# A change to a kernel

A Trainium2 kernel in raw Bass. Each change is traced through the code before it is run; then its result is given, and at the end why.

## The inputs

From the reference program:

~~~python
D_MODEL = 1024
BATCH = 1
SEQ = 256
DEPTH = 2
GRID_W = 64
CTX_LEN = 256
HEAD_DIM = 64
NORM_EPS = 1e-6
POOL_WIDTH = D_MODEL // 4
POOL_WINDOWS = (2, 4, 8, 16)
POOL_GROUP = POOL_WIDTH // 4
GLA_WIDTH = D_MODEL // 4
GLA_DK = 64
GLA_DV = 64
GLA_HEADS = GLA_WIDTH // GLA_DV
GLA_GATE_RANK = 16
GLA_GATE_NORM = 16.0
GLA_CHUNK = 64
ATTN_WIDTH = D_MODEL // 2
ATTN_Q_HEADS = ATTN_WIDTH // HEAD_DIM
ATTN_KV_HEADS = ATTN_Q_HEADS // 4
ATTN_KV_WIDTH = ATTN_KV_HEADS * HEAD_DIM
Q_BLOCK = 128
ROPE_THETA = 10000.0
MLP_HIDDEN = 4 * D_MODEL
IN_SIZES = (POOL_WIDTH,
            GLA_HEADS * GLA_DK, GLA_HEADS * GLA_DK,
            GLA_WIDTH, GLA_WIDTH,
            GLA_GATE_RANK, GLA_GATE_RANK,
            ATTN_WIDTH, ATTN_KV_WIDTH, ATTN_KV_WIDTH)
IN_WIDTH = sum(IN_SIZES)
MIX_WIDTH = POOL_WIDTH + GLA_WIDTH + ATTN_WIDTH
FOX_HEADS = 4
FOX_HEAD_DIM = 64
MOBA_HEADS = 4
MOBA_HEAD_DIM = 64
MOBA_BLOCK = 256
MOBA_TOPK = 3
MOBA_Q_CHUNK = 32
MLA_HEADS = 8
def setup_inputs(seed=0):
    out = dict(first_inputs(seed))
    for name, value in second_inputs(seed + 1).items():
        if name != "x":
            out[name + "_2"] = value
    return out
def setup_inputs(seed=0):
    import zlib
    import numpy as np
    out = dict(_drawn_inputs(seed))
    spreads = {}
    factors = {'g_mix': 3.351,
     's_pool': 3.046,
     'b_gate': 8.0,
     'g_gla': 8.0,
     'g_q': 8.0,
     'g_k': 8.0,
     'g_q_lat_2': 4.394}
    for name, (base, spread) in spreads.items():
        noise = np.random.default_rng([zlib.crc32(name.encode()), seed]).standard_normal(out[name].shape)
        drawn = base * np.exp(spread * noise) if base else spread * noise
        out[name] = __import__('jax').numpy.asarray(drawn.astype(out[name].dtype))
    for name, factor in factors.items():
        out[name] = (out[name] * factor).astype(out[name].dtype)
    return out
~~~

## The kernel

This version passes the check below. Parts that the changes do not touch are left out, as marked.

~~~python
import math
import numpy as np
import concourse.bass as bass
from concourse import mybir
from contextlib import ExitStack
D = 1024
P = 128
KT = D // P
L = 2
S = 256
TS = S // P
MODC = 512
# ... lines 13 to 37 left out
    at, out = 0, {}
# ... lines 39 to 47 left out
    at = sum(BATCHES[:b])
# ... lines 49 to 58 left out
    def take(m):
        got = mods[:m]
        del mods[:m]
        return got
# ... lines 63 to 81 left out
    at, out = [0] * NSLOT, {}
# ... lines 83 to 88 left out
def in1_jobs(l):
    out = []
    for c, (c0, c1) in enumerate(CH1):
        for t in range(4):
# ... lines 93 to 95 left out
            out.append((c, t, lo, hi, "s" if (l, len(out)) == (1, 1) else "va"[len(out) % 2]))
# ... lines 97 to 104 left out
def pairs1(l):
    return [(2 * s + q, hp, 256 * s) for s in range(2 if l < L - 1 else 1) for q in range(TS) for hp in range(4)]
# ... lines 107 to 122 left out
STEPS2 = [(kind, part[0], part[1]) for kind in ("fox", "moba")
# ... lines 124 to 127 left out
SCALE2 = {"fox": 1.0, "moba": 0.125, "mla": 96.0 ** -0.5}
# ... lines 129 to 134 left out
def trunks(nc, a, out):
# ... lines 136 to 139 left out
    X_AXIS = mybir.AxisListType.X
    ctx = ExitStack()
    with ctx:
# ... lines 143 to 150 left out
        actT_r = nc.alloc_sbuf_tensor_at("actT_r", [P, KT, 512], f32r, offset=base)
        ring_r = nc.alloc_sbuf_tensor_at("ring_r", [P, NSLOT, SLOT], f32r, offset=base + 4 * KT * 512)
        arena_r = nc.alloc_sbuf_tensor_at("arena_r", [P, ARENA], f32r, offset=base + 4 * (KT * 512 + NSLOT * SLOT))
        X = sb("X", [P, 4, D])
        params = sb("params", [P, 3972])
# ... lines 156 to 171 left out
        sqq = params[:, 3008:3520].rearrange("p (a n) -> p a n", a=2)
        sqk = params[:, 3520:3648]
        rot = [params[:, 3648 + 160 * i:3808 + 160 * i].rearrange("p (h f) -> p h f", f=16) for i in range(2)]
# ... lines 175 to 189 left out
        def carve(start, *shape, buf=arena):
            n = int(np.prod(shape))
            v = buf[:, start:start + n]
            assert start + n <= ARENA, (start, shape)
            if len(shape) == 2:
                v = v.rearrange("p (a b) -> p a b", a=shape[0])
            elif len(shape) == 3:
                v = v.rearrange("p (a b c) -> p a b c", a=shape[0], b=shape[1])
            return v
        xn = carve(0, 4, D)
        u = carve(0, 4, AV)
        V1 = carve(4 * AV, 4, P)
        M = carve(8320, KT, 512)
        mT = carve(8320 + 6 * 512, 2, 512)
        gate1 = t5
        bT = zspare[:, :].rearrange("p (j n) -> p j n", j=4)
        def mixer_views(l):
            own = SPLITS.index(("out1", l, 1)) % 2
            at, rest_at = WHI + SLOT * own, WHI + SLOT * (1 - own)
            qi = [carve(rest_at + 3072, 4, P), carve(at + 2560, 4, P)]
            return (carve(at, 4, 2, P), carve(at + 1024, 4, 2, P), carve(rest_at, 4, 512), carve(at + 2048, 4, P), qi,
                    carve(rest_at, 4, 512), carve(rest_at + 2048, 4, 256), carve(rest_at + 3584, 4, 32),
                    carve(rest_at + 3712, 16), carve(rest_at + 3728, 2, P))
        VIEWS1 = [mixer_views(l) for l in range(L)]
        def features(t):
            at, by = (AQ, 256) if t % 2 == 0 else (GK, 512)
            rows = u[:, :, at:at + 2 * by].rearrange("p f (d x) -> p f d x", d=2)[:, :, :, 0:256]
            return rows[:, 0:2], *[rows[:, f].rearrange("p d (h n) -> p d h n", h=2) for f in range(4)]
# ... lines 218 to 220 left out
        hid_hi = carve(0, 4, KT, P, buf=arena_r)
        hid_lo, hid_lo_r = carve(4096, 4, KT, P), carve(4096, 4, KT, P, buf=arena_r)
        act_lo, act_lo_r = carve(8320, KT, 512), carve(8320, KT, 512, buf=arena_r)
        act2_lo, act2_lo_r = actT[:, :, S:2 * S], actT_r[:, :, S:2 * S]
        tmpx = params[:, 0:1024].rearrange("p (a n) -> p a n", a=2)
        y2 = params[:, 0:2048].rearrange("p (t n) -> p t n", t=2)
        lat = carve(0, 2, LAT)
        cqT = carve(840, 2, S)
# ... lines 229 to 235 stand in the diff
        qfT = carve(5136, 4, S)
        kfT = carve(6160, 4, S)
        SP = carve(7184, 2, 512)
        ql = carve(8208, 2, 768)
        kc = carve(9744, 2, 768)
# ... lines 241 to 248 stand in the diff
        ggcol = cols[:, 92:108].rearrange("p (l k) -> p l k", l=2)
        diag2 = params[:, 2560:3328].rearrange("p (a n) -> p a n", a=6)
        sq2a = actT[:, 5, :]
        small2 = params[:, PAR2_SMALL_AT:PAR2_SMALL_AT + 388]
        mix_hi2 = [carve(8208, 4, S, buf=arena_r), carve(0, 4, S, buf=arena_r)]
        mix_lo2 = [carve(9232, 4, S, buf=arena_r), carve(1024, 4, S, buf=arena_r)]
        hid2_hi = carve(0, 22, S, buf=arena_r)
        hid2_lo, hid2_lo_r = carve(5632, 22, S), carve(5632, 22, S, buf=arena_r)
        sg2 = params[:, 2048:2560].rearrange("p (a n) -> p a n", a=2)
        junk2 = params[:, 2560:3072]
        bank = [ctx.enter_context(nc.psum_tensor(f"bank{i}", [P, 512], f32)) for i in range(5)]
        twin = ctx.enter_context(nc.psum_tensor("twin", [P, 2, 512], f32))
# ... lines 261 to 263 left out
        names = """cons_in slot_read par_in ga_in m_filled t5_stored t5_in out_stored
            v_filled v_emptied a_filled a_emptied s_filled s_emptied g_filled g_emptied v_step a_step
# ... lines 266 to 269 left out
        (cons_in, slot_read, par_in, ga_in, m_filled, t5_stored, t5_in, out_stored,
         v_filled, v_emptied, a_filled, a_emptied, s_filled, s_emptied, g_filled, g_emptied, v_step, a_step,
# ... lines 272 to 306 left out
        def par(at, name):
            s, n = at[name]
            return params[:, s:s + n]
        def par1(name):
            return par(p1at, name)
        def par2(name):
            s, n = p2at[name]
            s += PAR2_SMALL_AT - PAR2_BIG if s >= PAR2_BIG else 0
            return params[:, s:s + n]
# ... lines 316 to 335 left out
        gf = params[:, 1024:2048]
        mark = {}
# ... lines 338 to 340 left out
        def updates(kind, l):
            if kind == "par1":
                return sum(2 * len(tiles1(i)) for i in range(l))
            return updates("par1", L) + TS + 2 * TS * l
        block = ctx.enter_context(nc.Block())
        @block.sync
        def _(sp):
# ... lines 348 to 350 left out
            for key in LOADS:
                kind, l, c = key
                if kind == "par1":
                    if l > 0:
                        sp.wait_ge(x_ready, updates(kind, l))
                    sp.dma_start(params[:, 0:p1n], a["par1"][l]).then_inc(par_in, 16)
# ... lines 357 to 361 left out
                if kind == "par2b":
# ... lines 363 to 365 left out
                    sp.dma_start(params[:, 0:PAR2_BIG], a["par2"][l, :, 0:PAR2_BIG]).then_inc(par_in, 16)
# ... lines 367 to 408 left out
            for t in range(TS):
                sp.wait_ge(x_ready, updates("par2", L) - TS + 1 + t)
                sp.dma_start(out[0, t * P:(t + 1) * P, :], X[:, t, :]).then_inc(out_stored, 16)
            sp.wait_ge(out_stored, 16 * TS)
        @block.tensor
        def _(pe):
# ... lines 415 to 419 left out
            def take(r):
                banks, filled, emptied = rings[r]
                if k[r] >= len(banks):
                    pe.wait_ge(emptied, k[r] - len(banks) + 1)
                k[r] += 1
                return banks[(k[r] - 1) % len(banks)], filled
# ... lines 426 to 443 left out
            def through():
                k["unread"] += k["open"]
                k["open"] = 0
            def weights(key):
                through()
                pe.wait_ge(w_ready, SPLITS.index(key) + 1)
                k["open"] = 1
                return upper(key), lower(key)
# ... lines 452 to 455 left out
            def linear(out_, lhs, rhs, inc, order=range(KT), mixed=False, between=None):
                for i in order:
                    if between and i in INSIDE:
                        between(i)
                    if mixed:
                        pe.wait_ge(act_ready, nth(act_ready))
                    if k["turned"]:
                        who = actp_ready if i % 2 else act_ready
                        pe.wait_ge(who, nth(who))
                        k["turned"] -= 1
                    three(out_, lhs(i), rhs(i), i == order[0], i == order[-1], inc if i == order[-1] else None)
# ... lines 467 to 510 left out
                turn(tiles, "va", lambda ft, t: normal(n)[:, t, ft * P:(ft + 1) * P])
                k["turned"] = KT
            def done(r, n):
                pe.wait_ge(rings[r][2], n)
# ... lines 515 to 681 left out
            def mixer1(l):
# ... lines 683 to 687 left out
                done("s", k["s"])
                done("g", k["g"])
                at1["p"] = k["p"]
                done("a", mark["qT", l, 1])
                done("v", mark["qT", l, 3])
# ... lines 693 to 722 left out
                done("p", k["p"])
            def layer1(l):
# ... lines 725 to 729 left out
                for j, (c, t, lo, hi, r) in enumerate(in1_jobs(l)):
                    if l > 0 and j == 2:
                        normed([2, 3], 2 * l)
                    if c != last_c:
                        last_c, w = c, weights(("in1", l, c))
                    b, filled = take(r)
                    linear(b[:, 0:hi - lo], lambda i: [x[:, i, t * P:(t + 1) * P] for x in (actT_r, act_lo_r)],
# ... lines 737 to 741 left out
                through()
# ... lines 743 to 745 left out
                for half in range(2):
                    w = weights(("out1", l, half))
                    for t in tiles1(l):
                        b, filled = take("v")
                        linear(b[:, :], lambda i: [x[:, i, t * P:(t + 1) * P] for x in (actT_r, act_lo_r)],
# ... lines 751 to 755 left out
                if l == 0:
                    k["turned"] = KT
                    w = weights(("up1", 0, 0))
                    open_ = [take("s") for _ in range(2)]
                    def one_half(m, s, inc):
                        c = slice(S * s, S * s + S)
                        linear(open_[m][0][:, c], lambda i: [x[:, i, m * P:(m + 1) * P] for x in w],
                               lambda i: [x[:, i, c] for x in (actT_r, act_lo_r)], inc)
# ... lines 764 to 769 left out
                for q in range(4):
                    for c in (2 * q, 2 * q + 1):
                        if (l, c) != (0, 0):
                            w = weights(("up1", l, c))
                        for m in range(4):
# ... lines 775 to 779 left out
                            b, filled = take("va"[m % 2])
                            linear(b[:, 0:n], lambda i: [x[:, i, m * P:(m + 1) * P] for x in w],
                                   lambda i: [x[:, i, 0:n] for x in (actT_r, act_lo_r)], filled)
# ... lines 783 to 786 left out
                    for half in range(2):
                        w = weights(("down1", l, 2 * q + half))
# ... lines 789 to 799 left out
                through()
            def layer2(l):
                normed([0, 1], 2 * (L + l))
                def project(c, t):
                    c0, c1 = CH2[c]
                    if t == 0:
                        mark["w2"] = weights(("in2", l, c))
                    w = mark["w2"]
                    b, filled = take("va"[t])
                    linear(b[:, 0:c1 - c0], lambda i: [x[:, i, t * P:(t + 1) * P] for x in (actT_r, act2_lo_r)],
                           lambda i: [x[:, i, :] for x in w], filled)
                    mark["in2", l, c, t] = k["va"[t]]
                    if t == TS - 1:
                        through()
                def turned_heads(src, tok, rows, hp, r):
                    b, filled = take(r)
                    for e in range(2):
                        for t in range(TS):
                            tr(b[0:rows, S * e + t * P:S * e + (t + 1) * P], src(t, 2 * hp + e),
                               filled if e == 1 and t == 1 else None)
                    mark[tok, l, r, hp] = k[r]
                def scores(j):
                    kind, hs, q = STEPS2[j]
                    n = P * (q + 1)
                    for hp in sorted({h // 2 for h in hs}):
                        for r in "va":
                            done(r, mark[kind, l, r, hp])
                    b, filled = take("s")
                    for e, h in enumerate(hs):
# ... lines 829 to 835 stand in the diff
                def weights_turned(j):
                    pe.wait_ge(p2_ready, nth(p2_ready))
                    b, filled = take("a")
                    for c in range(4):
                        tr(b[:, c * P:(c + 1) * P], SP[:, j % 2, c * P:(c + 1) * P], filled if c == 3 else None)
                    mark["PT2", l, j] = k["a"]
                def values(j):
                    kind, hs, q = STEPS2[j]
                    done("a", mark["PT2", l, j])
                    b, filled = take("v")
                    for e, h in enumerate(hs):
                        v_ = vv[:, :, h, :] if kind == "mla" else vfm[:, :, h + 4 * (kind == "moba"), :]
# ... lines 848 to 850 left out
                def pair_turned(pr):
                    b, filled = take("v")
                    for i in range(2):
                        ft = 2 * pr + i
                        for t in range(TS):
# ... lines 856 to 864 left out
                for c in range(2):
                    for t in range(TS):
                        project(c, t)
# ... lines 868 to 874 left out
                for i in range(2):
                    for t in range(TS):
                        tr(b[:, S * i + t * P:S * i + (t + 1) * P], lat[:, t, CQ + i * P:CQ + (i + 1) * P],
                           filled if i == 1 and t == 1 else None)
                b, filled = take("v")
# ... lines 880 to 887 stand in the diff
                    for src, r in ((qa, "v"), (ka, "a")):
                        turned_heads(lambda t, h: src[:, 4 * t + h, :], "fox", 66, hp, r)
                pe.wait_ge(par_in, nth(par_in, 16))
                done("v", mark["lat", l])
                wq = par2("w_uq").rearrange("p (k n) -> p k n", k=2)
                wkv = par2("w_ukv")
                for t in range(TS):
# ... lines 895 to 897 left out
                                 lambda i: wq[:, i, 384 * n:384 * (n + 1)], filled, 2)
                    for n in range(2):
                        b, filled = take("a")
                        mm(b[:, :], ckvT[:, t * P:(t + 1) * P], wkv[:, 512 * n:512 * (n + 1)], inc=filled)
                mark["kv", l] = k["a"]
# ... lines 903 to 913 stand in the diff
                weights_turned(1)
                scores(2)
                scores(3)
                project(3, 1)
                done("v", mark["in2", l, 3, 0])
                done("a", mark["in2", l, 3, 1])
                for j in range(AHEAD, len(STEPS2) + AHEAD):
# ... lines 921 to 926 left out
                    if j == AHEAD:
                        pe.wait_ge(heads_ready, nth(heads_ready))
                        done("a", mark["kv", l])
                    if j in (AHEAD, AHEAD + 1):
                        for hp in (2 * (j - AHEAD), 2 * (j - AHEAD) + 1):
                            for src, r in ((ql, "v"), (kc, "a")):
                                turned_heads(lambda t, h: src[:, t, 96 * h:96 * h + 96], "mla", 96, hp, r)
# ... lines 934 to 947 left out
                done("v", mark["mix2", l, 2])
                w = weights(("out2", l, 0))
                banks = [take("v") for t in range(TS)]
# ... lines 951 to 958 left out
                done("a", mark["mix2", l, 3])
# ... lines 960 to 963 left out
                w = weights(("out2", l, 1))
                for t in range(TS):
                    b, filled = take("v")
                    linear(b[:, :], mixed(t), lambda i: [x[:, i, :] for x in w], filled)
                mark["y", l, 1] = k["v"]
                normed([0, 1], 2 * (L + l) + 1)
                for c in range(F2 // 256):
                    w = weights(("up2", l, c))
                    for m in range(2):
                        b, filled = take("s")
                        for g in range(2):
                            linear(b[:, S * g:S * (g + 1)],
                                   lambda i: [x[:, i, S * g + m * P:S * g + (m + 1) * P] for x in w],
                                   lambda i: [x[:, i, 0:S] for x in (actT_r, act2_lo_r)], filled if g == 1 else None)
                for half in range(2):
                    banks = [take("v") for t in range(TS)]
                    mark["y", l, 2 + half] = k["v"]
                    for c, (k0, k1) in enumerate(HC2):
                        w = weights(("down2", l, 3 * half + c))
# ... lines 983 to 990 left out
                through()
# ... lines 992 to 1008 left out
        def _(dve):
# ... lines 1010 to 1012 left out
            def step(ins, signal=v_step):
                ins.then_inc(signal, 1)
                dve.wait_ge(signal, nth(signal))
            def filled(r="v"):
                banks, s = {"v": (VB, v_filled), "s": (SB, s_filled), "g": (GB, g_filled)}[r]
                n = nth(s)
                dve.wait_ge(s, n)
                return banks[(n - 1) % len(banks)]
            def emptied(ins, r="v"):
                ins.then_inc(v_emptied if r == "v" else s_emptied, 1)
# ... lines 1023 to 1036 left out
            def mod_columns(b):
# ... lines 1038 to 1042 left out
                for vec in range(2):
                    step(tt(modc[:, b % 2, 0:n, :, vec], src[:, 0:n, :, vec], of, ALU.add),
                         v_emptied if vec == 1 else v_step)
# ... lines 1046 to 1059 left out
            def norm_tile(t, n):
                dve.wait_ge(sq_ready, nth(sq_ready))
                rstd([(t, 1, D)])
                step(v.tensor_scalar(normal(n)[:, t, :], X[:, t, :], rs[:, t:t + 1], None, ALU.mult), xn_ready)
# ... lines 1064 to 1142 left out
            def beside_in1(l, j):
# ... lines 1144 to 1160 left out
                if t in tiles1(l):
                    dve.wait_ge(a_emptied, mark["job", l, j - 1][1])
# ... lines 1163 to 1173 left out
            def heads(l):
# ... lines 1175 to 1181 left out
                dve.wait_ge(a_emptied, mark["qT", l, 1])
            def decays(l, tiles):
                ke4 = VIEWS1[l][2]
                for t in tiles:
                    dve.wait_ge(a_emptied, mark["dec", l, t])
# ... lines 1187 to 1205 left out
            def differences(l, t):
                dve.wait_ge(a_emptied, mark["bT", l, t])
# ... lines 1208 to 1284 left out
            def mixer1(l):
# ... lines 1286 to 1292 left out
                for i in range(n + 1):
                    if i + 1 < n:
                        largest1(l, i + 1)
                    for t in tiles:
                        w = WEIGHTED1[l][t]
                        if i == w:
                            if t == 0:
                                dve.wait_ge(a_emptied, mark["gT", l])
# ... lines 1301 to 1354 left out
            def layer1(l):
# ... lines 1356 to 1359 left out
                for j, (c, t, lo, hi, r) in enumerate(in1_jobs(l)):
# ... lines 1361 to 1368 left out
                    if r == "v":
# ... lines 1370 to 1374 left out
                        step(v.tensor_copy(u[:, t, c0 + lo:c0 + hi], b[:, 0:hi - lo]), v_emptied)
# ... lines 1376 to 1404 left out
                tiles = slice(0, len(tiles1(l)))
                for q in range(4):
                    for c in (2 * q, 2 * q + 1):
                        if l > 0:
                            split(after(("up1", l, c)))
                        for m in range(4):
# ... lines 1411 to 1414 left out
                            if m % 2 == 0 and (l, c, m) != (0, 0, 0):
                                b = filled()
                                step(v.tensor_scalar(low, b[:, 0:n].rearrange("p (t n) -> p t n", n=P), 0.0, None,
                                                     ALU.max), v_emptied)
# ... lines 1419 to 1446 left out
            def final_sum(t):
                dve.wait_ge(rstd_ready, nth(rstd_ready))
                step(v.scalar_tensor_tensor(out=X[:, t, :], in0=X[:, t, :], scalar=rs[:, t:t + 1], in1=gf,
                                            op0=ALU.mult, op1=ALU.mult), x_ready)
            def scaled(t, n):
                dve.wait_ge(rstd_ready, nth(rstd_ready))
                step(v.tensor_scalar(normal(n)[:, t, :], X[:, t, :], rs[:, t:t + 1], None, ALU.mult), xn_ready)
            def last_norms():
                c = slice(MODC, D)
                for t in range(TS):
                    b = filled()
                    step(tt(tmpx[:, t, :], b[:, :], GA[:, t // 2, c], ALU.mult), v_emptied)
                    step(tt(X[:, t, c], X[:, t, c], tmpx[:, t, :], ALU.add), x_ready)
# ... lines 1460 to 1472 left out
            def residual2(keys, behind):
                dve.wait_ge(ga_in, nth(ga_in, 32))
                for half in range(2):
                    c = slice(half * MODC, (half + 1) * MODC)
# ... lines 1477 to 1481 left out
                    for t in range(TS):
# ... lines 1483 to 1491 left out
                        step(tt(y2[:, t, c], b[:, :], GA[:, 0, c], ALU.mult), v_emptied)
                        if half == 1:
                            dve.wait_ge(rstd_ready, nth(rstd_ready))
                            step(v.scalar_tensor_tensor(out=X[:, t, :], in0=y2[:, t, :], scalar=rs[:, t:t + 1],
                                                        in1=X[:, t, :], op0=ALU.mult, op1=ALU.add), x_ready)
                for t in range(TS):
                    behind(t)
            def layer2(l):
                turned([0, 1], act2_lo, act2_lo_r)
# ... lines 1501 to 1503 left out
                step(v.tensor_copy(lat[:, 0, :], b[:, 0:LAT]), v_emptied)
                dve.wait_ge(a_emptied, mark["in2", l, 0, 1])
# ... lines 1506 to 1509 left out
                for t in range(TS):
# ... lines 1511 to 1516 left out
                for t in range(TS):
                    for i, (c0, c1, g) in enumerate(((CQ, CKV, "g_q_lat"), (CKV, KR, "g_kv_lat"))):
                        x = lat[:, t, c0:c1]
                        step(v.scalar_tensor_tensor(out=x, in0=x, scalar=rs[:, 2 * i + t:2 * i + t + 1],
                                                    in1=par2(g), op0=ALU.mult, op1=ALU.mult),
                             lat_ready if t == 1 and i == 1 else v_step)
                split(after(("in2", l, 1)))
                dve.wait_ge(flog_ready, nth(flog_ready))
                step(tt(lf[:, :, :], lf[:, :, :], lft[:, :, :], ALU.subtract), lf_ready)
                b = filled()
# ... lines 1527 to 1532 stand in the diff
                step(v.tensor_scalar(ka[:, :, 64:65], bc(b[:, 0:8], 2, 1), -1.0, None, ALU.mult))
                step(v.tensor_copy(qa[:, :, 65:66], bc(b[:, 0:8], 2, 1)), g_emptied)
                step(v.memset(vfm[:, :, :, 64:65], 1.0))
                step(v.memset(vv[:, :, :, 64:65], 1.0), qa_ready)
                b = filled()
                step(v.tensor_copy(cqT[:, :, :], b[:, :].rearrange("p (k n) -> p k n", k=2)), v_emptied)
# ... lines 1539 to 1546 stand in the diff
                                       b[0:rows, :].rearrange("p (h n) -> p h n", h=2)), v_emptied)
                table = const("rope2").rearrange("p (t c f) -> p t c f", t=2, c=2)
                t1 = lat[:, 0, 0:128].rearrange("p (h f) -> p h f", f=16)
                t2 = lat[:, 0, 128:256].rearrange("p (h f) -> p h f", f=16)
                def positions(t):
# ... lines 1552 to 1558 left out
                    step(v.tensor_copy(k8[:, :, 64:96], bc(kr, 1, 8)), heads_ready if t == 1 else v_step)
                def largest(j):
# ... lines 1561 to 1563 left out
                    if q == 0:
                        mask = t5[:, :, P:S] if kind == "moba" else bc(const("causal")[:, P:S], 1, 4)
# ... lines 1566 to 1568 left out
                    else:
                        for e, h in enumerate(hs):
                            mask = t5[:, h, :] if kind == "moba" else const("causal")
                            step(v.tensor_tensor_reduce(out=SP[:, j % 2, S * e:S * e + S], in0=b[:, S * e:S * e + S],
                                                        in1=mask, scale=1.0, scalar=-3.0e38, op0=ALU.add, op1=ALU.max,
                                                        accum_out=mx[:, at + e:at + e + 1]),
                                 s_emptied if e == 1 else v_step)
                    step(v.tensor_scalar(nm[:, at:at + len(hs)], mx[:, at:at + len(hs)], -SCALE2[kind], None, ALU.mult),
                         nm_ready)
                def weighted_sums(j):
                    kind, hs, q = STEPS2[j]
                    n = len(hs)
                    c0 = {"fox": 0, "moba": 256, "mla": 512}[kind] + 64 * hs[0]
# ... lines 1582 to 1585 left out
                    step(tt(o, x[:, :, 0:64], bc(rinv[:, 0:n], 2, 64), ALU.mult), v_emptied)
                def group_scales(at, n):
                    dve.wait_ge(rstd_ready, nth(rstd_ready))
                    for i in range(at, at + n):
                        step(v.tensor_scalar(diag2[:, i, :], ident, rs[:, i:i + 1], None, ALU.mult),
                             mixt_ready if i == at + n - 1 else v_step)
# ... lines 1592 to 1600 left out
                def rest_latents(t, b, signal):
                    dve.wait_ge(mixh_ready, nth(mixh_ready))
                    for i in range(4):
                        ins = rest2(4 + i, slice(t * P, (t + 1) * P), b[:, i * P:(i + 1) * P])
# ... lines 1605 to 1608 left out
                for hp in range(2):
                    turned_heads(qfT, 66, hp)
                for t in range(TS):
                    for n in range(2):
                        b = filled()
                        step(v.tensor_copy(ql[:, t, 384 * n:384 * n + 384], b[:, 0:384]), v_emptied)
# ... lines 1615 to 1622 stand in the diff
                    step(tt(t5[:, :, :], t5[:, :, :], bc(const("causal"), 1, 4), ALU.add))
                dve.wait_ge(a_emptied, mark["kv", l])
                positions(1)
                b = filled()
                step(v.tensor_copy(vfm[:, 0, :, 0:64], b[:, :].rearrange("p (h c) -> p h c", c=64)), v_emptied)
                largest(2)
                largest(3)
                for j in range(AHEAD, len(STEPS2) + AHEAD):
# ... lines 1631 to 1633 left out
                    if j in (AHEAD, AHEAD + 1):
                        for hp in (2 * (j - AHEAD), 2 * (j - AHEAD) + 1):
                            turned_heads(qcT, 96, hp)
# ... lines 1637 to 1648 left out
                    if j == 13:
                        group_scales(4, 1)
                        for pr in range(2):
                            b = filled()
                            dve.wait_ge(mixh_ready, nth(mixh_ready))
                            for i in range(2):
                                step(rest2(2 * pr + i, slice(0, S), b[:, S * i:S * i + S]),
                                     v_emptied if i == 1 else v_step)
                    if j == 14:
                        rest_latents(0, filled(), v_emptied)
                        nth(v_emptied)
# ... lines 1660 to 1663 left out
                rest_latents(1, AB[(mark["mix2", l, 3] - 1) % 2], a_emptied)
                residual2([[("out2", l, 0)], [("out2", l, 1)]], lambda t: norm_tile(t, 2 * (L + l) + 1))
                turned([0, 1], act2_lo, act2_lo_r)
# ... lines 1667 to 1693 left out
            for h in range(4):
                b = filled()
                step(v.tensor_scalar(t5rows[:, h, :], b[:, :], 8.0, None, ALU.mult), v_emptied)
# ... lines 1697 to 1704 left out
        def _(act):
            nth = counter()
            at1 = {}
            def step(ins, signal=a_step):
                ins.then_inc(signal, 1)
                act.wait_ge(signal, nth(signal))
            def filled(r="a"):
                banks, s = (AB, a_filled) if r == "a" else (SB, s_filled)
                n = nth(s)
                act.wait_ge(s, n)
                return banks[(n - 1) % len(banks)]
            def f(o, x, func, **kw):
                return nc.scalar.activation(o, x, func, **kw)
            def sums(b):
                act.wait_ge(m_filled, MODS.index(batch(b)[-1]) + 1)
                step(f(part_sums[:, b % 2, :], MB[:, :], ACT.Copy), sums_ready)
# ... lines 1721 to 1730 left out
            def squared(tiles, n):
                for t in tiles:
                    for _ in range(2 if n == 2 * L else 1):
                        if n:
                            act.wait_ge(x_ready, nth(x_ready))
                        step(f(normal(n)[:, t, :], X[:, t, :], ACT.Square, accum_out=ss[:, t:t + 1]), sq_ready)
                if n % 2:
                    gate_loads(n)
            def squares2(l, stage, half):
                n = mark["y", l, 2 * stage + half] - TS
                for t in range(TS):
# ... lines 1742 to 1744 left out
            def normed_half(s):
                c = slice(S * s, S * s + S)
                for ft in range(1, KT, 2):
                    b = filled()
                    step(f(act_lo[:, ft, c], b[:, 0:S], ACT.Identity, scale=modT[:, 1, ft, s:s + 1],
                           bias=modT[:, 0, ft, s:s + 1]), a_emptied)
                    step(f(actT_r[:, ft, c], act_lo[:, ft, c], ACT.Copy), acth_ready)
            def normed_halves(n):
                for t in range(4):
                    act.wait_ge(x_ready, nth(x_ready))
                    step(f(normal(n)[:, t, :], X[:, t, :], ACT.Square, accum_out=ss[:, t:t + 1]), sq_ready)
# ... lines 1756 to 1763 left out
            def normed(tiles, n):
# ... lines 1765 to 1769 left out
                for ft in range(1, KT, 2):
                    b = filled()
                    for s in range(len(tiles) // 2):
                        last = s == len(tiles) // 2 - 1
                        step(f(lo[:, ft, S * s:S * s + S], b[:, S * s:S * s + S], ACT.Identity,
                               scale=modT[:, 1, ft, s:s + 1], bias=modT[:, 0, ft, s:s + 1]),
                             a_emptied if last else a_step)
# ... lines 1777 to 1789 left out
            def mixed_high(l, ks):
                n = P * len(tiles1(l))
                for i in ks:
                    if i < 2:
                        act.wait_ge(v_emptied, mark["pool", l])
                    elif i >= 4:
                        act.wait_ge(v_emptied, mark["pv", l, len(pairs1(l)) - 8 + i])
# ... lines 1797 to 1822 left out
            def gated_heads(l):
                n = P * len(tiles1(l))
                for dst, scale in ((VIEWS1[l][0], 0.125), (VIEWS1[l][1], 1.0)):
                    for hp in range(2):
                        b = filled()
                        step(f(dst[:, 0:n // P, hp, :], b[:, 0:n].rearrange("p (t n) -> p t n", n=P), ACT.Copy, scale=scale),
                             a_emptied)
            def logs(l, t):
                b = filled()
                step(f(bT[:, :, :], b[:, :].rearrange("p (j n) -> p j n", j=4), ACT.Copy), a_emptied)
# ... lines 1833 to 1839 left out
            def main_scores(l, t):
                AT = VIEWS1[l][3]
                for pr in range(2):
                    n = mark["AT", l, t] - 1 + pr
                    act.wait_ge(v_filled, n)
                    step(f(AT[:, 2 * pr:2 * pr + 2, :], VB[(n - 1) % 2][:, 0:256].rearrange("p (h i) -> p h i", h=2),
                           ACT.Copy), main_ready)
# ... lines 1847 to 1849 left out
            def pooling(l):
                n = P * len(tiles1(l))
                for g in range(2):
                    b = filled()
                    step(f(mT[:, g, 0:n], b[:, 0:n], ACT.Copy), a_emptied)
            def gated_turned(l, t):
                b = filled()
                step(f(M[:, 2:4, t * P:(t + 1) * P], b[:, 0:256].rearrange("p (k n) -> p k n", k=2), ACT.Copy),
                     a_emptied)
# ... lines 1859 to 1866 left out
            def turned1(l, i):
# ... lines 1868 to 1870 left out
                step(f(VIEWS1[l][5][:, i % 4, :], b[:, :], ACT.Copy), a_emptied)
            def spread(l, p):
                n = mark["pv", l, p]
                act.wait_ge(v_filled, n)
                step(f(VIEWS1[l][9][:, p % 2, :], VB[(n - 1) % 2][:, P:2 * P], ACT.Copy), spread_ready)
# ... lines 1876 to 1918 left out
            def layer1(l):
# ... lines 1920 to 1925 left out
                def projected(c, t, lo, hi, r):
                    b = filled(r)
                    c0 = CH1[c][0]
                    if c == 0:
                        step(f(V1[:, t, :], b[:, AV - c0:hi], ACT.Copy))
                        hi = AV - c0
                    step(f(u[:, t, c0 + lo:c0 + hi], b[:, 0:hi - lo], ACT.Copy), a_emptied if r == "a" else s_emptied)
# ... lines 1933 to 1957 left out
                tiles = slice(0, len(tiles1(l)))
                for q in range(4):
                    for c in (2 * q, 2 * q + 1):
                        split(after(("up1", l, c)))
                        for m in (1, 3) if (l, c) != (0, 0) else (0, 1, 3):
# ... lines 1963 to 1966 left out
                            step(f(low, b[:, 0:n].rearrange("p (t n) -> p t n", n=P), ACT.Relu),
                                 a_emptied if r == "a" else s_emptied)
                            step(f(low, low, ACT.Square))
                            step(f(hid_hi[:, tiles, i, :], low, ACT.Copy), hsq_ready)
                    for half in range(2):
                        split(after(("down1", l, 2 * q + half)))
            def layer2(l):
# ... lines 1974 to 1977 left out
                step(f(lat[:, 1, :], b[:, 0:LAT], ACT.Copy), a_emptied)
                split(after(("in2", l, 1)))
                act.wait_ge(fneg_ready, nth(fneg_ready))
                softplus(lft[:, :, :], flog_ready)
                b = filled()
# ... lines 1983 to 1990 stand in the diff
                           ACT.Copy), a_emptied)
                def exponents2(j):
                    kind, hs, q = STEPS2[j]
                    n, at = P * (q + 1), 4 * (j % 2)
                    act.wait_ge(nm_ready, nth(nm_ready))
# ... lines 1996 to 1999 left out
                def weights_turned(j):
                    b = filled()
                    step(f(PT2[j % 2], b[:, :], ACT.Copy), a_emptied)
                def high_latents(t, b):
                    for i in range(4):
                        step(f(mix_hi2[1][:, i, t * P:(t + 1) * P], b[:, i * P:(i + 1) * P], ACT.Copy,
                               scale=ggcol[:, l, 4 + i:5 + i]), mixh_ready if i == 3 else a_step)
                for hp in range(2):
                    turned_heads(kfT, 66, hp)
                for t in range(TS):
                    for n in range(2):
                        b = filled()
                        kv = b[:, :].rearrange("p (h e c) -> p h e c", h=4, e=2)
                        k8 = kc[:, t, :].rearrange("p (h c) -> p h c", h=8)
                        step(f(k8[:, 4 * n:4 * n + 4, 0:64], kv[:, :, 0, :], ACT.Copy))
# ... lines 2015 to 2022 stand in the diff
                exponents2(2)
                b = filled()
                step(f(vfm[:, 1, :, 0:64], b[:, :].rearrange("p (h c) -> p h c", c=64), ACT.Copy), a_emptied)
                exponents2(3)
                for j in range(AHEAD, len(STEPS2) + AHEAD):
# ... lines 2028 to 2031 left out
                    if j in (AHEAD, AHEAD + 1):
                        for hp in (2 * (j - AHEAD), 2 * (j - AHEAD) + 1):
                            turned_heads(kcT, 96, hp)
                    if j in (8, 9):
                        split_part(("out2", l, 0), j - 8)
                    if j == 9:
                        act.wait_ge(v_emptied, mark["pv2", l, 5])
# ... lines 2039 to 2042 left out
                    if j == 11:
                        act.wait_ge(v_emptied, mark["pv2", l, 7])
                        step(f(sq2a, mix2[:, 0, 512:1024], ACT.Square, accum_out=ss[:, 4:5]), gsq_ready)
                        sums(L + l + 1)
                    if j == 13:
                        for pr in range(2):
                            n = mark["mix2", l, pr]
                            act.wait_ge(v_filled, n)
                            for i in range(2):
                                step(f(mix_hi2[0][:, 2 * pr + i, :], VB[(n - 1) % 2][:, S * i:S * i + S], ACT.Copy,
# ... lines 2053 to 2063 left out
                nth(a_emptied)
# ... lines 2065 to 2078 left out
            act.dma_start(X[:, 0:2, :], a["x"][0].rearrange("(t p) d -> p t d", p=P)).then_inc(x_in, 16)
            act.dma_start(X[:, 2:4, :], a["ctx"][0].rearrange("(t p) d -> p t d", p=P)).then_inc(x_in, 16)
# ... lines 2081 to 2089 left out
        def _(pool):
# ... lines 2091 to 2094 left out
            for kind, *what in handed:
# ... lines 2096 to 2100 left out
                elif kind == "t5":
                    pool.wait_ge(v_emptied, 4)
# ... lines 2103 to 2117 left out
def constants():
# ... lines 2119 to 2135 left out
    out["rope1"] = r1.reshape(TS, P, 64).transpose(1, 0, 2).reshape(P, 128)
# ... lines 2137 to 2139 left out
    out["rope2"] = r2.reshape(TS, P, 32).transpose(1, 0, 2).reshape(P, 64)
# ... lines 2141 to 2151 left out
    band = band.reshape(4, TS, P, S).transpose(2, 1, 0, 3).reshape(P, 2048)
# ... lines 2153 to 2161 left out
    at, n = offsets(CONST)[0]["bias"]
# ... lines 2163 to 2206 left out
~~~

## The check

Each version is built for the chip and then run in the instruction-level simulator with its race detector on. The run must end, and the outputs must be finite and agree with the reference within bounds. A version can fail by a data race, a semaphore race, a deadlock, NaN or inf, wrong values, a read of memory that it has not written, or a refusal by the build. The simulator fills memory that was never written with NaN and refuses most reads of bytes that still belong to an earlier tile.

## Change 1, to the kernel above

~~~diff
--- before.py
+++ after.py
@@ -229,7 +229,6 @@
         ckvT = carve(1352, S)
         qa = carve(1608, 8, 66)
         ka = carve(2136, 8, 66)
-        qkm = carve(2664, 2, 512)
         qcT = carve(0, 8, S)
         kcT = carve(2048, 8, S)
         vfm = carve(4096, 2, 8, 65)
@@ -241,8 +240,8 @@
         vv = carve(11280, 2, 8, 65)
         lf = carve(12320, 2, 4)
         lft = carve(12328, 2, 4)
-        qmT = params[0:64, 0:1024].rearrange("p (h n) -> p h n", h=4)
-        kmT = params[0:64, 1024:2048].rearrange("p (h n) -> p h n", h=4)
+        qmT = X[:, 3, :].rearrange("p (h n) -> p h n", h=4)
+        kmT = X[:, 2, 0:512].rearrange("p (m n) -> p m n", m=2)
         PT2 = [zspare[:, :], params[:, 2048:2560]]
         mix2 = actT[:, 0:4, :].rearrange("p (t a) n -> p t (a n)", t=2)
         sq2 = actT[:, 4, :]
@@ -829,7 +828,7 @@
                         if kind == "fox":
                             lhs, rhs = qfT[0:66, h, q * P:(q + 1) * P], kfT[0:66, h, 0:n]
                         elif kind == "moba":
-                            lhs, rhs = qmT[:, h, q * P:(q + 1) * P], kmT[:, h, 0:n]
+                            lhs, rhs = qmT[:, h, q * P:(q + 1) * P], kmT[:, h // 2, 0:n]
                         else:
                             lhs, rhs = qcT[0:96, h, q * P:(q + 1) * P], kcT[0:96, h, 0:n]
                         mm(b[:, n * e:n * e + n], lhs, rhs, inc=filled if h == hs[-1] else None)
@@ -880,8 +879,14 @@
                 for t in range(TS):
                     tr(b[:, t * P:(t + 1) * P], lat[:, t, CKV:KR], filled if t == 1 else None)
                 mark["lat", l] = k["v"]
-                for t in range(TS):
-                    project(2, t)
+                w = weights(("in2", l, 2))
+                for m in (0, 2, 1, 3):
+                    r = "va"[m // 2]
+                    b, filled = take(r)
+                    linear(b[:, 0:S], lambda i: [x[:, i, m * P:(m + 1) * P] for x in w],
+                           lambda i: [x[:, i, 0:S] for x in (actT_r, act2_lo_r)], filled)
+                    mark["moba", l, r, m % 2] = k[r]
+                through()
                 pe.wait_ge(qa_ready, nth(qa_ready))
                 done("a", mark["in2", l, 1, 1])
                 for hp in range(2):
@@ -903,11 +908,6 @@
                 scores(0)
                 scores(1)
                 fill()
-                done("v", mark["in2", l, 2, 0])
-                done("a", mark["in2", l, 2, 1])
-                for hp in range(2):
-                    for at, r in ((0, "v"), (256, "a")):
-                        turned_heads(lambda t, h: qkm[:, t, at + 64 * h:at + 64 * h + 64], "moba", 64, hp, r)
                 fill()
                 project(3, 0)
                 weights_turned(0)
@@ -1527,6 +1527,8 @@
                 step(v.tensor_scalar(qa[:, 0:4, 0:64], b[:, 0:256].rearrange("p (h c) -> p h c", h=4), 0.125, None,
                                      ALU.mult))
                 step(v.tensor_copy(ka[:, 0:4, 0:64], b[:, 256:512].rearrange("p (h c) -> p h c", h=4)), v_emptied)
+                if l == 0:
+                    step(v.memset(X[:, 3, :], 0.0))
                 step(v.memset(qa[:, :, 64:65], 1.0))
                 step(v.memset(ka[:, :, 65:66], 1.0))
                 b = filled("g")
@@ -1539,8 +1541,11 @@
                 b = filled()
                 step(v.tensor_copy(ckvT, b[:, 0:S]), v_emptied)
                 split(after(("in2", l, 2)))
-                b = filled()
-                step(v.tensor_copy(qkm[:, 0, :], b[:, :]), v_emptied)
+                for m in range(2):
+                    b = filled()
+                    for e in range(2):
+                        rows = slice(64 * e, 64 * e + 64)
+                        step(v.tensor_copy(qmT[rows, 2 * m + e, :], b[rows, 0:S]), v_emptied if e == 1 else v_step)
                 def turned_heads(dst, rows, hp):
                     b = filled()
                     step(v.tensor_copy(dst[0:rows, 2 * hp:2 * hp + 2, :],
@@ -1615,8 +1620,6 @@
                     if t == 0:
                         positions(0)
                 largest(0)
-                for hp in range(2):
-                    turned_heads(qmT, 64, hp)
                 largest(1)
                 if l == 0:
                     dve.wait_ge(t5_in, 16)
@@ -1983,8 +1986,9 @@
                 step(f(qa[:, 4:8, 0:64], b[:, 0:256].rearrange("p (h c) -> p h c", h=4), ACT.Copy, scale=0.125))
                 step(f(ka[:, 4:8, 0:64], b[:, 256:512].rearrange("p (h c) -> p h c", h=4), ACT.Copy), a_emptied)
                 split(after(("in2", l, 2)))
-                b = filled()
-                step(f(qkm[:, 1, :], b[:, :], ACT.Copy), a_emptied)
+                for m in range(2):
+                    b = filled()
+                    step(f(kmT[:, m, :], b[:, 0:S], ACT.Copy), a_emptied)
                 def turned_heads(dst, rows, hp):
                     b = filled()
                     step(f(dst[0:rows, 2 * hp:2 * hp + 2, :], b[0:rows, :].rearrange("p (h n) -> p h n", h=2),
@@ -2015,8 +2019,6 @@
                         step(f(vv[:, t, 4 * n:4 * n + 4, 0:64], kv[:, :, 1, :], ACT.Copy), a_emptied)
                 exponents2(0)
                 gate_loads(2 * (L + l))
-                for hp in range(2):
-                    turned_heads(kmT, 64, hp)
                 exponents2(1)
                 weights_turned(0)
                 weights_turned(1)
~~~

### Trace

1. The diff, hunk by hunk.
   - `qkm` (arena 2664 to 3688) is removed.
   - `qmT` moves from `params[0:64, 0:1024]` to `X[:, 3, :]`, shape [128, 4, 256]. `kmT` moves from `params[0:64, 1024:2048]` to `X[:, 2, 0:512]`, shape [128, 2, 256].
   - `scores` for moba reads `kmT[:, h // 2, 0:n]`, with 128 contraction rows.
   - PE: `project(2, t)` becomes four `linear` calls with weights stationary, two on ring v and two on ring a, setting `mark["moba", l, r, m % 2]`.
   - PE: two `done` waits and the four moba `turned_heads` are removed.
   - DVE: a memset of `X[:, 3, :]` is added at l == 0.
   - DVE: the `qkm[:, 0, :]` copy becomes two banks with two half-partition copies each.
   - DVE: the moba `turned_heads` after `largest(0)` are removed.
   - ACT: the `qkm[:, 1, :]` copy becomes two `kmT` copies, and its moba `turned_heads` are removed.

2. Shapes of the new product. `w = weights(("in2", l, 2))` gives hi and lo views of the 512-column chunk. The old full-bank copy and the offsets 0 and 256 confirm q in columns 0:256 and k in 256:512. The stationary operand is `x[:, i, m * P:(m + 1) * P]`, 128 columns; the moving one is `x[:, i, 0:S]`, 256 columns. The result is W.T @ actT, 128 features by 256 tokens, in half a bank. `up2` uses the same operand pairs and order. Each `linear` starts its own group at `i == order[0]`, one group per bank.

3. Head layout. m=0 holds q heads 0 and 1 in rows 0:64 and 64:128; m=1 holds heads 2 and 3. DVE's first trip, m=0: e=0 writes `qmT[0:64, 0]`, e=1 writes `qmT[64:128, 1]`. Its last, m=1, e=1, writes `qmT[64:128, 3]` from the same rows of the bank. ACT writes k heads 0 and 1 to `kmT[:, 0]`, and 2 and 3 to `kmT[:, 1]`. For h=3 the score multiplies `qmT[:, 3]`, zero in rows 0:64, by `kmT[:, 1]`, whose rows 64:128 hold head 3. The unwanted head contributes 0 times finite data. The 0.125 factor stays in `SCALE2`.

4. Are the zero halves written before the first read? `step(v.memset(X[:, 3, :], 0.0))` runs in layer2(0), after the fox copies and before the moba banks are drained, and `step` waits for completion. It covers all 1024 columns on 128 partitions. In layer2(1), only the same nonzero halves are rewritten, so the zeros stand unless another writer touches X tile 3. Printed layer2 writers of X are `residual2` (t in 0, 1), and `final_sum` and `last_norms` also cover only the tiles of `TS`. Closed on the printed lines; hidden aliases of X cannot be checked.

5. Are X tiles 2 and 3 dead by then? The ctx DMA loads them; layer1(1) still normalises them through `normed([2, 3], 2 * l)`. After that `in1` has consumed them, `last_norms` handles `TS` tiles, and the output DMA sends `X[:, t, :]` for t 0 and 1. Is ACT's first `kmT` write ordered behind DVE's read of tile 2 in that norm? DVE's scaled copy signals `xn_ready`, which precedes PE's transposes, and ACT is much later on `a_filled` from PE. Likewise ACT's square signals `sq_ready` before DVE scales, so the memset is ordered behind it.

6. Ring v around the new code: project(0,0), project(1,0), cqT, ckvT, moba m=0, moba m=1, then fox. DVE drains `lat`, `qa/ka`, `cqT`, `ckvT`, two moba banks, then `turned_heads(qfT)`. The order agrees. Each moba bank raises `v_emptied` once, at e == 1; e == 0 raises `v_step`. Ring a: project(0,1), project(1,1), m=2, m=3, then fox; ACT drains `lat`, `qa/ka`, two `kmT` banks, then `kfT`. Also equal. Both sides drop from three moba uses to two per ring.

7. Can the earlier second use deadlock? m=1 on v needs the ckvT bank emptied. DVE does that directly after cqT, with no later PE result needed; the old project(2,0) already needed cqT emptied, hence the g result before it. m=3 on a needs project(1,1) emptied. ACT first splits the in2 chunk 2, which PE needs anyway, then waits `fneg_ready` and runs `softplus`. These come from the first latents and the old chain required them before PE's g product. DVE's `split(after(("in2", l, 2)))` still precedes its moba banks; in2 chunk 1 was released by project(1,1)'s `through()`, so no release from chunk 2 is visibly required. `weights` calls `through()` first and one `through()` follows the four groups, the same count as `project`. No cycle appears.

8. Removed waits. The removed `done("v", mark["in2", l, 2, 0])` and its partner protected only `qkm`. `scores` asks `done(r, mark["moba", l, r, hp])` for both rings; m order 0, 2, 1, 3 sets v/0, a/0, v/1, a/1, all four keys. `done("v", mark["moba", l, "v", 0])` therefore waits until both half copies have finished. The marks used in waits are counts from `k`, so later ones shift along with the fewer takes.

9. Later order after the removed transposes. PE: project(3,0) takes v after the four wq banks; the bank it reuses was drained before DVE's `largest(0)`. ACT: after kv it runs exponents 0 and 1, then `weights_turned` 0 and 1, then the v bank of project(3,1), matching PE. DVE: `largest(1)`, `positions(1)`, then project(3,0). Is a fixed bank parity used? Printed direct reads use `(n - 1) % 2` from marks. Closed for those lines.

10. Reuse across layers. In layer2(1), DVE and ACT overwrite `qmT` and `kmT` after receiving bank fills from PE far behind the layer2(0) moba scores. The Trainium skill's page on TensorE says matmuls start and complete in program order, so those fills prove the old reads finished. `kcT` over the former `qkm` region meets fewer readers than before. `params[:, 0:2048]` loses writers only, and the wq reads remain ahead of DVE's `y2` through `v_filled`.

11. Legality. Half copies read one PSUM operand starting at partition 0 or 64 and write X at the same start. The score operands are float32 SBUF tiles of 128 rows, with at most 256 moving columns. There is no new allocation.

12. Weighing. No certain fault is found. The riskiest access is PE reading the full-height `qmT`, half from the layer2(0) memset; it is closed by the stepped memset ahead of the copies and by `done("v", mark["moba", ...])`. What remains is hidden use of X tiles 2 and 3 or of the old in2 marks. The forecast is a pass.

Verdict before the run: it passes the check (chance of passing: 86 in 100).

### Result

The version passed the check. It also gave the right result on a Trainium2 chip.

## Why change 1 passed

A near version failed with a data race:

~~~text
PsumBankConflict: PSUM bank conflict (core 0): PE WRITE(twin) and the earlier PE WRITE(twin) both use PSUM bank 5, partitions 0-31, and nothing orders them: the earlier instruction is PE instruction #5674 and engine PE is only synchronized with PE instructions through #5623. PSUM collision: two Tensor Engine matmuls from different row tiles (stationary operands at SBUF partitions 0 and 64, tiling mode 64x128) write the same PSUM bank quadrant (partitions 0-127 and 0-127) without ordering. The PE array runs different row tiles of one tiling mode concurrently; on trn2 this is NRT error 1004 (PSUM_COLLISION) at 4 or more fp32 columns per matmul and silently wrong sums at 1-2 columns.
[cut]
~~~

From that version to this one (the hunks that bear on the fault; 2 others are left out):

~~~diff
--- before.py
+++ after.py
@@ -241,5 +241,6 @@
         lf = carve(12320, 2, 4)
         lft = carve(12328, 2, 4)
-        qkmT = X[:, 2, :].rearrange("p (m n) -> p m n", m=4)
+        qmT = X[:, 3, :].rearrange("p (h n) -> p h n", h=4)
+        kmT = X[:, 2, 0:512].rearrange("p (m n) -> p m n", m=2)
         PT2 = [zspare[:, :], params[:, 2048:2560]]
         mix2 = actT[:, 0:4, :].rearrange("p (t a) n -> p t (a n)", t=2)
@@ -828,6 +829,5 @@
                             lhs, rhs = qfT[0:66, h, q * P:(q + 1) * P], kfT[0:66, h, 0:n]
                         elif kind == "moba":
-                            rows = slice(64 * (h % 2), 64 * (h % 2) + 64)
-                            lhs, rhs = qkmT[rows, h // 2, q * P:(q + 1) * P], qkmT[rows, 2 + h // 2, 0:n]
+                            lhs, rhs = qmT[:, h, q * P:(q + 1) * P], kmT[:, h // 2, 0:n]
                         else:
                             lhs, rhs = qcT[0:96, h, q * P:(q + 1) * P], kcT[0:96, h, 0:n]
@@ -1528,4 +1528,6 @@
                                      ALU.mult))
                 step(v.tensor_copy(ka[:, 0:4, 0:64], b[:, 256:512].rearrange("p (h c) -> p h c", h=4)), v_emptied)
+                if l == 0:
+                    step(v.memset(X[:, 3, :], 0.0))
                 step(v.memset(qa[:, :, 64:65], 1.0))
                 step(v.memset(ka[:, :, 65:66], 1.0))
@@ -1540,7 +1542,9 @@
                 step(v.tensor_copy(ckvT, b[:, 0:S]), v_emptied)
                 split(after(("in2", l, 2)))
-                for m in (0, 2):
+                for m in range(2):
                     b = filled()
-                    step(v.tensor_copy(qkmT[:, m, :], b[:, 0:S]), v_emptied)
+                    for e in range(2):
+                        rows = slice(64 * e, 64 * e + 64)
+                        step(v.tensor_copy(qmT[rows, 2 * m + e, :], b[rows, 0:S]), v_emptied if e == 1 else v_step)
                 def turned_heads(dst, rows, hp):
                     b = filled()
~~~

The risk lies in the moba scores. `scores(j)` puts the heads of `hs` side by side in one bank from `take("s")`. The near version read `qkmT[rows, h // 2, ...]` with `rows = slice(64 * (h % 2), 64 * (h % 2) + 64)`, so even heads used stationary rows at partition 0 and odd heads rows at 64. Its message names two PE writes to bank 5 (`twin`) from those two row tiles, mode 64x128, with nothing ordering them.

The deciding rule stands in the message and in the Trainium skill's PSUM page: different row tiles may not write one bank at the same time, and queue order does not prevent it.

This version reads `qmT[:, h, ...]` and `kmT[:, h // 2, 0:n]`. Each moba matmul contracts all 128 partitions, so the two heads no longer occupy separate row tiles. The sum stays right because `step(v.memset(X[:, 3, :], 0.0))` comes before the copies, and `qmT[rows, 2 * m + e, :]` fills only the half belonging to its head; the neighbour's keys meet zeros. The kernel before the change took 64 rows starting at partition 0 for every head, so it had one row tile. The pass was also seen on the chip; no chip run of the near version is shown.

The trace in hindsight. The forecast was right. Steps 3, 4 and 8 decided it: head placement, the zeroed halves and both `done` waits hold. The trace never asked about row tiles sharing a bank; step 11 notes "128 rows" only as legality, so the main hazard was closed by fact but not by reasoning. Step 9 is false in "the v bank of project(3,1)": `take("va"[t])` with t = 1 takes ring a, which is what ACT's `filled()` reads. Step 10 is false in "loses writers only": the moba scores read the old `qmT` and `kmT` in `params[0:64, 0:2048]`, so that region loses those readers too, which does no harm. Steps 4, 5 and 7 leaned on left-out lines for other users of X and for the split order; the pass settles those doubts for this program.

To carry over. When a change moves matmul operands to another start partition or alters their row count, check the row tile of every matmul that writes the same PSUM bank. Where zero padding widens the contraction instead, check that the zeros are written first and never overwritten.
